# A change to a kernel

A Trainium2 kernel in Tile. Each change is traced through the code before it is run; then its result is given, and at the end why.

## The inputs

From the reference program:

~~~python
D_MODEL = 1024
BATCH = 1
SEQ = 2048
DEPTH = 1
DEC_BATCH = 1
DEC_SEQ = 64
PAST_LEN = 512
CHUNK = 64
D_MIX = D_MODEL
SSM_WIDTH = D_MIX // 2
SSM_GROUP = 16
SSM_GROUPS = SSM_WIDTH // SSM_GROUP
SSM_STATE = 64
SSM_BLOCK = 128
ATTN_WIDTH = D_MIX - SSM_WIDTH
HEAD_DIM = 64
N_HEADS = ATTN_WIDTH // HEAD_DIM
Q_BLOCK = 128
ATTN_SCALE = HEAD_DIM ** -0.5
NORM_EPS = 1e-6
IN_WIDTH = 2 * SSM_WIDTH + 4 * ATTN_WIDTH + N_HEADS
IN_SPLITS = [SSM_WIDTH, 2 * SSM_WIDTH, 2 * SSM_WIDTH + ATTN_WIDTH, 2 * SSM_WIDTH + 2 * ATTN_WIDTH,
             2 * SSM_WIDTH + 3 * ATTN_WIDTH, 2 * SSM_WIDTH + 4 * ATTN_WIDTH]
kernel_name = 'hymba_s5_fox_stream_step'
~~~

The reference program's inputs, by name, type and shape:

~~~text
x_prompt: float32 [1, 2048, 1024]
x_sample: float32 [1, 64, 1024]
cache_k: float32 [1, 1, 512, 8, 64]
cache_v: float32 [1, 1, 512, 8, 64]
cache_logf: float32 [1, 1, 512, 8]
state_ssm_re: float32 [1, 1, 32, 64]
state_ssm_im: float32 [1, 1, 32, 64]
c_prompt: float32 [1, 1024]
c_sample: float32 [1, 1024]
w_ada: float32 [1, 1024, 3072]
b_ada: float32 [1, 3072]
norm_g: float32 [1, 1024]
w_in: float32 [1, 1024, 3080]
b_f: float32 [1, 8]
q_norm_g: float32 [1, 64]
k_norm_g: float32 [1, 64]
ssm_log_dt: float32 [1, 32]
ssm_a_re: float32 [1, 32, 64]
ssm_a_im: float32 [1, 32, 64]
ssm_b_re: float32 [1, 32, 64, 16]
ssm_b_im: float32 [1, 32, 64, 16]
ssm_c_re: float32 [1, 32, 16, 64]
ssm_c_im: float32 [1, 32, 16, 64]
ssm_d: float32 [1, 32, 16]
w_glu: float32 [1, 512, 512]
b_glu: float32 [1, 512]
w_out: float32 [1, 1024, 1024]
~~~

## The kernel

This version passes the check below. Parts that the changes do not touch are left out, as marked.

~~~python
import math
from contextlib import ExitStack
from types import SimpleNamespace
import concourse.bass as bass
import concourse.tile as tile
from concourse import mybir
F32 = mybir.dt.float32
F32R = mybir.dt.float32r
BF16 = mybir.dt.bfloat16
AF = mybir.ActivationFunctionType
ALU = mybir.AluOpType
AX = mybir.AxisListType
PSUM = bass.MemoryType.PSUM
DRAM = bass.MemoryType.DRAM
P = 128
D = 1024
KT = D // P
SEQ = 2048
DEC = 64
NT = SEQ + DEC
PAST = 512
G = 32
NS = 64
PG = 16
SW = 512
H = 8
# ... lines 27 to 29 left out
NEG = -1e30
PI = math.pi
TC = 8
NCH = SEQ // TC
NCS = DEC // TC
# ... lines 35 to 42 stand in the diff
AHEAD = 2000
GATE_AT = 1
SETUP_AT = 3
LOGF_AT = 7
S5_STEPS = 3
# ... lines 48 to 55 left out
R_A1 = (110.25, 200)
R_GLU = (24, 62)
R_CST = (200, 207.75)
class Region:
    def __init__(self, nc, *segs, bufs=1):
        self.nc = nc
        self.segs = []
        self.add(segs)
        self.bufs = bufs
        self.rings = {}
    def add(self, segs):
        self.segs += [[int(1024 * a), int(1024 * b)] for a, b in segs]
    def take(self, n):
        for s in self.segs:
            if s[1] - s[0] >= n:
                s[0] += n
# ... lines 72 to 78 stand in the diff
        if key not in self.rings:
            self.ring(key, -(-n // 32) * 32, bufs or self.bufs)
        size, i, slots, made = self.rings[key]
        self.rings[key][1] += 1
        assert n <= size
        at = slots[i % len(slots)]
        if (at, n, dtype) not in made:
            made[at, n, dtype] = self.nc.alloc_sbuf_tensor_at(
                "%s_%d_%d" % (key, at, len(made)), [P, math.prod(shape[1:])], dtype, offset=SBUF + at).ap()
        return shaped(made[at, n, dtype], shape, dtype)
class Banks:
    def __init__(self, mem, *banks):
        self.banks = [mem[b] for b in banks]
    def tile(self, shape, dtype, name=None, tag=None):
        t = self.hold()
        self.free(t)
        return shaped(t[:, :math.prod(shape[1:])], shape, dtype)
    def hold(self):
        return self.banks.pop(0)
    def free(self, t):
        self.banks.append(t)
# ... lines 100 to 108 left out
def Step(tc, a, o, ctx):
    nc = tc.nc
    V, S, PL, PE = nc.vector, nc.scalar, nc.gpsimd, nc.tensor
    def pool(name, bufs=1, space=None, es=ctx, **kw):
        if space is not None:
            kw["space"] = space
        return es.enter_context(tc.tile_pool(name=name, bufs=bufs, **kw))
    def bc(ap, shape):
        return ap.to_broadcast(shape)
    def padd(out, x, y, op=ALU.add):
        PL.tensor_tensor(out, x, y, op=op)
# ... lines 120 to 125 left out
    k_p = o["k_p"][0, 0].rearrange("t h d -> t (h d)")
    v_p = o["v_p"][0, 0].rearrange("t h d -> t (h d)")
    k_s = o["k_s"][0, 0].rearrange("t h d -> t (h d)")
    v_s = o["v_s"][0, 0].rearrange("t h d -> t (h d)")
    ck = a["cache_k"][0, 0].rearrange("t h d -> t (h d)")
    cv = a["cache_v"][0, 0].rearrange("t h d -> t (h d)")
# ... lines 132 to 136 left out
    dram = pool("dram", 1, DRAM)
    u_d = dram.tile([NT, SW], F32, name="u_d")
    q_d = dram.tile([NT, SW], F32, name="q_d")
    z_d = dram.tile([D, NT], F32, name="z_d")
    ys_d = dram.tile([NT, SW], F32, name="ys_d")
    ma_d = dram.tile([SW, NT], F32, name="ma_d")
# ... lines 143 to 150 stand in the diff
    PL.affine_select(out=ident, in_=ident, compare_op=ALU.not_equal, fill=1.0, base=0,
                     pattern=[[-1, P]], channel_multiplier=1)
    identr = cst.tile([P, P], F32R, name="identr")
    V.tensor_copy(identr, ident)
    identb = cst.tile([P, P], BF16, name="identb")
    V.tensor_copy(identb, ident)
    ones = cst.tile([P, P], F32, name="ones")
    V.memset(ones, 1.0)
    triu = cst.tile([P, P], F32, name="triu")
    PL.memset(triu, 1.0)
    PL.affine_select(out=triu, in_=triu, compare_op=ALU.is_ge, fill=0.0, base=0,
                     pattern=[[1, P]], channel_multiplier=-1)
    mskf = tmp.tile([P, P], F32, name="mskf")
    V.memset(mskf, 0.0)
    PL.affine_select(out=mskf, in_=mskf, compare_op=ALU.is_ge, fill=NEG, base=0,
                     pattern=[[-1, P]], channel_multiplier=1)
    m_qk = cst.tile([P, P], BF16, name="m_qk")
    V.tensor_copy(m_qk, mskf)
    mskt = tmp.tile([P, P], F32, name="mskt")
    V.memset(mskt, 0.0)
    PL.affine_select(out=mskt, in_=mskt, compare_op=ALU.is_ge, fill=NEG, base=0,
                     pattern=[[1, P]], channel_multiplier=-1)
    m_kq = cst.tile([P, P], BF16, name="m_kq")
    V.tensor_copy(m_kq, mskt)
    rj = cst.tile([P, P], F32, name="rj")
    PL.memset(rj, 0.0)
    PL.affine_select(out=rj, in_=rj, compare_op=ALU.not_equal, fill=1.0, base=64,
                     pattern=[[-1, P]], channel_multiplier=1)
    PL.affine_select(out=rj, in_=rj, compare_op=ALU.not_equal, fill=-1.0, base=-64,
                     pattern=[[-1, P]], channel_multiplier=1)
    kg = cst.tile([P, HD], F32, name="kg")
    qg = cst.tile([P, HD], F32, name="qg")
    bfb = cst.tile([P, H], F32, name="bfb")
    def params():
        nc.sync.dma_start(bfb, a["b_f"][0].partition_broadcast(P))
        nc.sync.dma_start(kg, a["k_norm_g"][0].partition_broadcast(P))
        nc.sync.dma_start(qg, a["q_norm_g"][0].partition_broadcast(P))
        V.tensor_scalar(qg, qg, HD ** -0.5, None, op0=ALU.mult)
    mhalf = cst.tile([P, 1], F32, name="mhalf")
    V.memset(mhalf, -0.5)
    mcol = cst.tile([P, 52], F32, name="mcol")
    gsc = cst.tile([P, KT, 2], F32, name="gsc")
    shf = cst.tile([P, KT, 2], F32, name="shf")
# ... lines 194 to 200 stand in the diff
            V.tensor_copy(hi, x)
        else:
            S.copy(hi, x)
        if el is V:
            V.tensor_tensor(lo, x, hi, op=ALU.subtract)
        else:
            padd(lo, x, hi, ALU.subtract)
# ... lines 208 to 211 left out
    def table(name):
        seen = [i for i in nc.cur_bb.bb.instructions if isinstance(i, mybir.InstActivation) and i.func in old]
# ... lines 214 to 218 left out
    def logexp(out, x, func, **kw):
        tc.add_manual_dep(S.activation(out, x, func, **kw).ins, both[0].name, nosync)
    both = []
    def mm3(ps, ah, al, bh, bl, first, last):
        PE.matmul(ps, ah, bh, start=first, stop=False)
        PE.matmul(ps, ah, bl, start=False, stop=False)
        PE.matmul(ps, al, bh, start=False, stop=last)
# ... lines 226 to 228 left out
        nc, V, S, PL, PE, a = e.nc, e.V, e.S, e.PL, e.PE, e.a
        self.e = e
        self.sb = sb = Region(e.nc, R_S5C)
        self.wp = Region(e.nc, (R_S5K[0], R_S5U[1] - 4), (18, 36), (54, 72), bufs=4)
        self.ps = Banks(e.psum, 5, 6, 7)
        rows = sb.tile([P, P], F32, name="rows")
# ... lines 235 to 242 left out
        pt = self.ps.tile([P, 512], F32, name="pt")
# ... lines 244 to 249 left out
        V.tensor_scalar(sg, th, 0.5, 0.5, op0=ALU.mult, op1=ALU.add)
# ... lines 251 to 263 left out
        nc, V, S, PL, PE = e.nc, e.V, e.S, e.PL, e.PE
        mt = self.mt
        w = self.wp.tile([P, KT, 512], F32, name="wada")
        for k2 in range(2):
# ... lines 268 to 271 left out
        pm = self.ps.tile([P, 512], F32, name="pm")
# ... lines 273 to 279 left out
            pt = self.ps.tile([P, 512], F32, name="pt")
# ... lines 281 to 286 left out
                pt = self.ps.tile([P, 512], F32, name="pt")
                PE.matmul(pt[:32], self.sel[:, s], ms, start=True, stop=True)
                gt = self.sb.tile([1, 512], F32, name="gt", bufs=2)
# ... lines 290 to 299 left out
class InProj:
# ... lines 301 to 307 left out
        self.ps = Banks(e.psum, 2, 3, 4)
# ... lines 309 to 317 left out
        nc, V, S = e.nc, e.V, e.S
        xs = []
        for t0, r, s in self.tiles(g)[i0:i0 + 2]:
# ... lines 321 to 331 left out
        nc, V, S, PL, PE = e.nc, e.V, e.S, e.PL, e.PE
        hi = self.ht.tile([P, KT, 576], F32R, tag="hi", name="hi")
        lo = self.ht.tile([P, KT, 576], F32R, tag="lo", name="lo")
        self.h[g] = (hi, lo)
        ts = self.tiles(g)
# ... lines 337 to 344 left out
                pt = self.pst.tile([P, 2, 256], F32, tag="tr", name="tr")
# ... lines 346 to 357 left out
        hi, lo = [], []
# ... lines 359 to 372 left out
    def natural(self, kind, part, gs, w=None):
        e = self.e
        nc, V, S, PL, PE = e.nc, e.V, e.S, e.PL, e.PE
        base = {"u": 0, "q": 1024, "k": 1536, "v": 2048}[kind] + 256 * part
        f = kind == "u" and part == 0
        wh, wl, n = w or self.weights([base] + ([3072] if f else []), [256] + ([8] if f else []))
        c0 = 256 * part
        for g in gs:
            hi, lo = self.h[g]
            ts = self.tiles(g)
            for i, (t0, r, s) in enumerate(ts):
                pm = self.ps.tile([P, 512], F32, tag="mm", name="mm")
# ... lines 385 to 392 left out
                else:
# ... lines 394 to 396 left out
                    S.activation(t[:r], pm[:r, :256], AF.Square)
                    V.tensor_reduce(ss[:r], tv, axis=AX.X, op=ALU.add)
                    e.rsq(ss[:r], ss[:r], HD)
                    gw = e.qg if kind == "q" else e.kg
                    V.tensor_tensor(tv, pv, e.bc(ss[:r].unsqueeze(2), [r, 4, HD]), op=ALU.mult)
                    V.tensor_tensor(tv, tv, gw[:r].unsqueeze(1).to_broadcast([r, 4, HD]), op=ALU.mult)
# ... lines 403 to 409 stand in the diff
        wh, wl, n = self.weights([base], [256])
        for g in gs:
            hi, lo = self.h[g]
            for c in range(2):
                row = 256 * part + P * c
                for t0, w in ([(0, 512)] if g < 3 else [(0, 288), (288, 288)]):
                    pm = self.ps.tile([P, 512], F32, tag="mm", name="mm")
                    for k in range(KT):
                        cs = slice(c * P, c * P + P)
                        e.mm3(pm[:, :w], wh[k][:, cs], wl[k][:, cs], hi[:, k, t0:t0 + w], lo[:, k, t0:t0 + w],
                              k == 0, k == KT - 1)
                    th = self.ev.tile([P, 512], F32, tag="th", name="th")
                    if e.both:
                        V.tensor_scalar(th[:, :w], pm[:, :w], -40.0, None, op0=ALU.max)
                        e.logexp(th[:, :w], th[:, :w], AF.Exp, scale=-1.0)
                        e.logexp(th[:, :w], th[:, :w], AF.Ln, bias=1.0)
                        e.logexp(th[:, :w], th[:, :w], AF.Exp, scale=-1.0)
                        V.scalar_tensor_tensor(th[:, :w], th[:, :w], 2.0, pm[:, :w], op0=ALU.mult, op1=ALU.mult)
                    else:
# ... lines 429 to 434 stand in the diff
        sb = self.ev
        lf = e.lf
        ab = sb.tile([P, 17, H], F32, tag="lab", name="lab", bufs=1)
        S.activation(ab, lf, AF.Abs)
        e.logexp(ab, ab, AF.Exp, scale=-1.0)
        e.logexp(ab, ab, AF.Ln, bias=1.0)
        V.scalar_tensor_tensor(lf, lf, 0.0, ab, op0=ALU.min, op1=ALU.subtract)
# ... lines 442 to 447 left out
        for src, n, c0 in ((lf, 16, 0), (cl, 5, 16)):
            w = n * H
            sv = src[:, :n].rearrange("p t h -> p (t h)")
            pc = ps.tile([P, 512], F32, name="pc")
            PE.matmul(pc[:, :w], e.triu, sv, start=True, stop=True)
            pt = ps.tile([P, 512], F32, name="pt")
            PE.matmul(pt[:, :w], e.ones, sv, start=True, stop=True)
            off = sb.tile([P, 16, H], F32, tag="off", name="off", bufs=1)
# ... lines 456 to 467 stand in the diff
        self.cp = Region(e.nc, R_S5C)
        self.kp = Region(e.nc, R_S5K, bufs=2)
        self.wk = Region(e.nc, R_S5W, bufs=2)
        self.up = Region(e.nc, R_S5U, R_X, bufs=2)
        self.ps = Banks(e.psum, 5, 6, 7)
    def setup(self):
        e = self.e
        nc, V, S, PL, PE, a = e.nc, e.V, e.S, e.PL, e.PE, e.a
        cp = self.cp
        sb = Region(e.nc, (R_S5K[0], R_S5U[1]))
        def tl(name, shape, p=sb):
            return p.tile([P] + shape, F32, name=name)
        rows = tl("prow", [4, P])
# ... lines 481 to 488 left out
        pt = self.pst.tile([P, 512], F32, tag="tr", name="tr")
# ... lines 490 to 499 left out
        def ts(out, x, s1, s2=None, op0=ALU.mult, op1=ALU.add):
# ... lines 501 to 509 left out
        S.activation(self.r8, lam, AF.Exp, scale=float(TC))
        ang = tl("ang", [G])
        tt(ang, aim, dt, ALU.mult)
        kk = tl("kk", [G])
        ts(kk, ang, 1.0 / (2 * PI))
        ts(kk, kk, 12582912.0, op0=ALU.add)
# ... lines 516 to 536 left out
        hs = tl("hs", [G])
        S.activation(hs, ang, AF.Sin, scale=0.5)
# ... lines 539 to 565 left out
        r0 = (tl("wa", [G]), tl("wb", [G]))
# ... lines 567 to 637 left out
            pt = self.pst.tile([P, 512], F32, tag="tr", name="tr")
# ... lines 639 to 650 left out
        nc, V, S, PL, PE = e.nc, e.V, e.S, e.PL, e.PE
        gs = slice(GS * s, GS * s + GS)
# ... lines 653 to 661 left out
        pt = self.pst.tile([P, 512], F32, tag="tr", name="tr")
# ... lines 663 to 672 left out
        pt = self.pst.tile([P, 512], F32, tag="tr", name="tr")
# ... lines 674 to 676 left out
        kd = wk.tile([P, 2 * TC - 1, PG], F32, tag="kd", name="kd", bufs=1)
# ... lines 678 to 695 left out
        for eng, out, x, y, op in ((V, co, bi, br, ALU.subtract), (PL, si, br, bi, ALU.add)):
            ov = out[:, :, 0:NCH].rearrange("p g (a b) -> p g a b", b=16)
            tmp = wk.tile(sh, F32, tag="tmp", name="tmp", bufs=1)
# ... lines 699 to 723 left out
        nc, V, S, PL, PE = e.nc, e.V, e.S, e.PL, e.PE
# ... lines 725 to 732 left out
            pt = self.pst.tile([P, 512], F32, tag="tr", name="tr")
# ... lines 734 to 768 left out
        V.tensor_tensor(aa, aa, bb, op=ALU.add)
# ... lines 770 to 772 left out
        nc, V, S, PL, PE = e.nc, e.V, e.S, e.PL, e.PE
# ... lines 774 to 797 left out
    def final(self):
        e = self.e
        nc, V, S, PL, PE = e.nc, e.V, e.S, e.PL, e.PE
# ... lines 801 to 804 left out
        pt = self.pst.tile([P, 512], F32, tag="tr", name="tr")
# ... lines 806 to 808 left out
        V.tensor_copy(xo[:2 * G], pt[:2 * G, :P])
        for s, n in enumerate("ps"):
            nc.sync.dma_start(e.o["re_" + n].rearrange("l b g n -> (l b g) n"), xo[G * s:G * s + G, 0:64])
            nc.sync.dma_start(e.o["im_" + n].rearrange("l b g n -> (l b g) n"), xo[G * s:G * s + G, 64:128])
# ... lines 813 to 896 stand in the diff
        if qt < 4:
            nc.sync.dma_start(qn, e.q_d[512 * qt:512 * qt + 512, c].rearrange("(t p) c -> p t c", p=P))
# ... lines 899 to 949 stand in the diff
        lead = None
        for j, (dst, lhs, rhs) in enumerate(ops):
            with ExitStack() as c:
                if lead is not None:
                    c.enter_context(e.tc.issue_after(lead.ins))
                    c.enter_context(e.tc.high_priority(offset=AHEAD))
                x = e.PE.matmul(dst, lhs, rhs, start=first and j < 2, stop=last and j >= n - 2, skip_group_check=True)
            lead = lead or x
    def attend(self, hp, qt, pieces, q):
# ... lines 959 to 1022 stand in the diff
        e.logexp(w[:, :n], pt[:, :n], AF.Ln, scale=2.0)
        e.logexp(w[:, :n], w[:, :n], AF.Exp, scale=-1.0)
# ... lines 1025 to 1036 stand in the diff
            hp, qt = order[i]
            for kd in kinds(qt):
                if (hp, kd) not in kv:
                    last = max(j for j, t in enumerate(order) if t[0] == hp and kd in kinds(t[1]))
                    kv[hp, kd] = yield from self.keys(hp, kd, last)
            first[i] = [kv[hp, kd] for kd in kinds(qt)], (yield from self.queries(hp, qt, i))
# ... lines 1043 to 1056 stand in the diff
                a = operands(i + 1) if i + 1 < len(order) else iter(())
                n = na[i + 1] if i + 1 < len(order) else 0
                d = b = 0
                for wait in guard(i):
                    yield wait
                    b += not wait
                    while not wait and d < n * b / nb[i]:
                        wait = next(a, None)
                        d += not wait
# ... lines 1066 to 1110 stand in the diff
                    count -= 1
            next(main, None)
            self.cur = i + 1
        for _ in ahead:
            pass
class Glu:
# ... lines 1117 to 1121 left out
    def steps(self):
        e = self.e
        nc, V, S, PL, PE = e.nc, e.V, e.S, e.PL, e.PE
# ... lines 1125 to 1127 left out
        for k in range(0, 4, 2):
            st = wk.tile([P, 2, SW], F32, tag="yn", name="wgs", bufs=1)
            nc.sync.dma_start(st, e.w_glu[P * k:P * k + 256].rearrange("(k p) c -> p k c", p=P))
            e.split(st, wh[:, k:k + 2], wl[:, k:k + 2])
        for t0, w in self.groups:
# ... lines 1133 to 1141 left out
                pt = self.pst.tile([P, 2, 256], F32, tag="tr", name="gtr")
# ... lines 1143 to 1153 left out
            for j in range(2):
# ... lines 1155 to 1160 left out
                for c in range(2):
                    cs = slice((2 * j + c) * P, (2 * j + c + 1) * P)
                    for k in range(4):
                        _, yh, yl = yt[k // 2]
# ... lines 1165 to 1172 left out
                e.logexp(xw, xw, AF.Exp, scale=-1.0)
                e.pmul(xw, xw, yt[j][0][:, :, :w])
                e.pmul(xw, xw, z[:, :, :w])
                nc.sync.dma_start(e.ms_d[256 * j:256 * j + 256, t0:t0 + w].rearrange("(k p) t -> p k t", p=P), xw)
                yield
class Out:
# ... lines 1179 to 1185 stand in the diff
        e = self.e
        for k in range(KT):
            for n in range(2):
                h, l = (self.mem[0].tile([P, 512], F32R, name="o%s%d%d" % (x, k, n)) for x in "hl")
                st = self.mem[0].tile([P, 512], F32, name="ost", bufs=3)
                e.nc.sync.dma_start(st, e.w_out[P * k:P * k + P, 512 * n:512 * n + 512])
# ... lines 1192 to 1194 left out
    def steps(self, tiles):
        e = self.e
        nc, V, S, PL, PE = e.nc, e.V, e.S, e.PL, e.PE
        wk = self.mem[1]
        for i in tiles:
            t0, r, s = (P * i, P, 0) if i < 16 else (SEQ, DEC, 1)
# ... lines 1201 to 1226 left out
def body(tc, a, o):
    with ExitStack() as top:
        e = Step(tc, a, o, top)
        ip = InProj(e)
        s5 = S5(e)
        ip.pst = s5.pst = Banks(e.psum, 0, 1)
# ... lines 1233 to 1241 left out
        kc = {}
        done = [0]
# ... lines 1244 to 1257 left out
        for half in ((0, 1), (2, 3)):
# ... lines 1259 to 1266 left out
            for part in range(10):
# ... lines 1268 to 1270 left out
                if not half[0] and part == SETUP_AT:
                    s5.setup()
                    kc.update({0: s5.consts(0), 1: s5.consts(1)})
                if half[0] and part == LOGF_AT:
                    while done[0] <= NSET:
                        s5_step()
# ... lines 1277 to 1291 stand in the diff
        "c_sample", "w_ada", "b_ada", "norm_g", "w_in", "b_f", "q_norm_g", "k_norm_g", "ssm_log_dt", "ssm_a_re",
        "ssm_a_im", "ssm_b_re", "ssm_b_im", "ssm_c_re", "ssm_c_im", "ssm_d", "w_glu", "b_glu", "w_out"]
_OUTS = [("y_p", (1, SEQ, D)), ("y_s", (1, DEC, D)), ("k_p", (1, 1, SEQ, H, HD)), ("v_p", (1, 1, SEQ, H, HD)),
         ("lf_p", (1, 1, SEQ, H)), ("re_p", (1, 1, G, NS)), ("im_p", (1, 1, G, NS)), ("k_s", (1, 1, DEC, H, HD)),
         ("v_s", (1, 1, DEC, H, HD)), ("lf_s", (1, 1, DEC, H)), ("re_s", (1, 1, G, NS)), ("im_s", (1, 1, G, NS))]
# ... lines 1297 to 1306 left out
    for i, (name, shape) in enumerate(_OUTS):
# ... lines 1308 to 1312 left out
~~~

## The check

Each version is built for the chip and then run in the instruction-level simulator with its race detector on. The run must end, and the outputs must be finite and agree with the reference within bounds. A version can fail by a data race, a semaphore race, a deadlock, NaN or inf, wrong values, a read of memory that it has not written, or a refusal by the build. The simulator fills memory that was never written with NaN and refuses most reads of bytes that still belong to an earlier tile. Tile gives a tile its slot at its first write; tiles of one tag take their slots in the order in which the code first writes them, while other ready work may be reordered; a deadlock over slots is found when the kernel is built.

## Change 1, to the kernel above

~~~diff
--- before.py
+++ after.py
@@ -35,8 +35,7 @@
 GS = 2
 NSET = G // GS
 SBUF = 16512
-BUFS = dict(kn=2, kx=2, qn=2, q1=1, q2=2, sa=4, s1=5, s2=4, kw=8, ks=28, vt=8, p=9)
-LEAD = 60
+LEAD = 25
 PVG = 2
 DIV = 2
 GL = 16
@@ -72,7 +71,7 @@
                 return s[0] - n
         raise ValueError("region too small for %d bytes: %s" % (n, self.segs))
     def ring(self, tag, size, bufs):
-        self.rings[tag] = [size, 0, [self.take(size) for _ in range(bufs)], {}]
+        self.rings.setdefault(tag, [size, 0, [], {}])[2].extend(self.take(size) for _ in range(bufs))
     def tile(self, shape, dtype, name=None, tag=None, bufs=None):
         n = math.prod(shape[1:]) * (2 if dtype == BF16 else 4)
         key = tag or name
@@ -143,8 +142,10 @@
     ms_d = dram.tile([SW, NT], F32, name="ms_d")
     gt_d = dram.tile([2, D], F32, name="gt_d")
     kd_d = dram.tile([NSET, 32 * GS * (2 * TC - 1), PG], F32, name="kd_d")
+    cb_d = dram.tile([H, 21 * P], F32, name="cb_d")
     cst = Region(nc, R_CST)
-    psum = [pool("bank%d" % i, 1, PSUM).tile([P, 512], F32, name="bank%d" % i) for i in range(8)]
+    twin = [pool("twin%d" % i, 1, PSUM).tile([P, 1024], F32, name="twin%d" % i) for i in range(4)]
+    psum = [twin[i // 2][:, 512 * (i % 2):512 * (i % 2) + 512] for i in range(8)]
     tmp = Region(nc, (0, 2))
     ident = cst.tile([P, P], F32, name="ident")
     PL.memset(ident, 0.0)
@@ -194,7 +195,7 @@
     hbg = cst.tile([P, 4], F32, name="hbg")
     lf = cst.tile([P, 17, H], F32, name="lf")
     V.memset(lf, 0.0)
-    cn = cst.tile([P, 21, H, 4], F32R, name="cn")
+    cm = cst.tile([P, H, 21], F32, name="cm")
     def split(x, hi, lo, eh=None, el=None):
         eh = eh or S
         if eh is V:
@@ -403,7 +404,7 @@
                 out_p, out_s = {"u": (e.u_d[:SEQ], e.u_d[SEQ:]), "q": (e.q_d[:SEQ], e.q_d[SEQ:]),
                                 "k": (e.k_p, e.k_s), "v": (e.v_p, e.v_s)}[kind]
                 nc.sync.dma_start(out_p[t0:t0 + r, c0:c0 + 256] if s == 0 else out_s[:, c0:c0 + 256], t[:r])
-    def gates(self, part, gs):
+    def gates(self, part, gs, between=None):
         e = self.e
         nc, V, S, PL, PE = e.nc, e.V, e.S, e.PL, e.PE
         base = (512 if part < 2 else 2560) + 256 * (part % 2)
@@ -429,6 +430,8 @@
                         S.activation(th[:, :w], pm[:, :w], AF.Tanh, scale=0.5)
                         V.scalar_tensor_tensor(th[:, :w], th[:, :w], 1.0, pm[:, :w], op0=ALU.add, op1=ALU.mult)
                     nc.sync.dma_start(e.z_d[row:row + P, 512 * g + t0:512 * g + t0 + w], th[:, :w])
+                    if between:
+                        between()
     def logf(self, ps):
         e = self.e
         nc, V, S, PL, PE = e.nc, e.V, e.S, e.PL, e.PE
@@ -456,12 +459,8 @@
             V.memset(off[:, 0], 0.0)
             for t in range(1, n):
                 V.tensor_tensor(off[:, t], off[:, t - 1], pt[:, (t - 1) * H:t * H], op=ALU.add)
-            cm = sb.tile([P, 16, H], F32, tag="lab", name="cm", bufs=1)
-            V.scalar_tensor_tensor(cm[:, :n], off[:, :n], -1.0, pc[:, :w].rearrange("p (t h) -> p t h", h=H),
-                                   op0=ALU.mult, op1=ALU.subtract)
-            V.tensor_copy(e.cn[:, c0:c0 + n, :, 0], e.bc(e.ones[:, 0:1].unsqueeze(2), [P, n, H]))
-            V.tensor_copy(e.cn[:, c0:c0 + n, :, 1], cm[:, :n])
-            V.tensor_tensor(e.cn[:, c0:c0 + n, :, 2], cm[:, :n], e.cn[:, c0:c0 + n, :, 1], op=ALU.subtract)
+            V.scalar_tensor_tensor(e.cm.rearrange("p h t -> p t h")[:, c0:c0 + n], off[:, :n], -1.0,
+                                   pc[:, :w].rearrange("p (t h) -> p t h", h=H), op0=ALU.mult, op1=ALU.subtract)
 class S5:
     def __init__(self, e):
         self.e = e
@@ -813,84 +812,112 @@
 class Attn:
     def __init__(self, e):
         self.e = e
-        self.mem = Region(e.nc, R_A1, (R_GLU[1], R_A1[0]), (0, R_GLU[0]), bufs=2)
-        for tag, kb in (("kn", 2), ("kx", 4.125), ("qn", 2), ("q1", 4.125), ("q2", 2.125), ("sa", 2), ("s1", 2),
-                        ("s2", 2), ("kw", 0.25), ("ks", 2), ("vt", 2)):
-            self.mem.ring(tag, int(1024 * kb), BUFS[tag])
-        self.taken, self.until, self.cur = {}, {}, 0
-        self.pst, self.pst_, self.po = (Banks(e.psum, *b) for b in ((5, 6, 0, 7, 1), (2, 3), (4,)))
-        V = e.V
-        qc = self.mem.tile([P, 4], F32, name="qc", bufs=1)
-        V.memset(qc, 1.0)
-        V.memset(qc[:, 0:1], 0.0)
-        self.qc = self.mem.tile([P, 4], F32R, name="qcr", bufs=1)
-        V.tensor_copy(self.qc, qc)
-    def claim(self, pool, shape, tag, bufs, last, dtype=F32R):
+        self.mem = mem = Region(e.nc, R_A1, (R_GLU[1], R_A1[0]), (0, R_GLU[0]), bufs=2)
+        mem.ring("kn", 2048, 2)
+        mem.ring("qn", 2048, 2)
+        self.kb = mem.tile([P, 20 * P + DEC], F32R, name="kb", bufs=1)
+        self.mq = [mem.tile([P, 4, 73], F32R, name="mq%d" % hp, bufs=1) for hp in range(4)]
+        for tag, kb, n in (("qs", 2, 6), ("sm", 2, 3), ("pb", 1, 2), ("kw", 0.25, 4), ("vn", 0.5, 2), ("cw", 0.5, 2),
+                           ("cb", 4, 3), ("vt", 2, 2), ("ks", 2, 13), ("cb", 4, 3), ("vt", 2, 5), ("ks", 2, 5),
+                           ("p", 4, 5), ("acc", 4, 2)):
+            mem.ring(tag, int(1024 * kb), n)
+        self.taken, self.until, self.cur, self.seen = {}, {}, 0, 0
+        self.given = []
+        self.pst, self.po = (Banks(e.psum, *b) for b in ((4, 5, 6), (7,)))
+        self.st = 0
+    def bias(self):
+        e = self.e
+        nc, V, S, PE = e.nc, e.V, e.S, e.PE
+        zero = self.mem.tile([P, 512], F32, tag="kn", name="zero")
+        V.memset(zero, 0.0)
+        one = self.mem.tile([P, 8], F32, tag="cw", name="one")
+        V.memset(one, 1.0)
+        at = self.mem.rings["ks"][2]
+        tmp = Region(e.nc, (at[0] / 1024, at[0] / 1024 + 20))
+        cx = tmp.tile([P, 21, P], F32R, name="cx")
+        for t in range(0, 21, 4):
+            n = min(4, 21 - t)
+            V.tensor_copy(cx[:, t:t + n], zero.rearrange("p (t c) -> p t c", c=P)[:, :n])
+        ct = tmp.tile([P, 2, P], F32, name="ct")
+        cf = e.cm.rearrange("p h t -> p (h t)")
+        pt = self.pst.tile([P, 512], F32, tag="tr", name="tr")
+        PE.transpose(pt[:, :P], cf[:, :P], e.ident)
+        PE.transpose(pt[:21 * H - P, P:2 * P], cf[:, P:], e.ident)
+        V.tensor_copy(ct[:, 0], pt[:, :P])
+        V.tensor_copy(ct[:21 * H - P, 1], pt[:21 * H - P, P:2 * P])
+        rows = e.cb_d.rearrange("h (t p) -> (h t) p", p=P)
+        nc.sync.dma_start(rows[:P], ct[:, 0])
+        nc.sync.dma_start(rows[P:], ct[:21 * H - P, 1])
+        for h in range(2):
+            V.tensor_copy(cx[:, :, 64 * h], e.bc(one[:, 0:1], [P, 21]))
+            c = e.cm.rearrange("p (a b) t -> p t a b", b=2)[:, :, :, h]
+            hi, lo = (cx[:, :, 64 * h + 1:64 * h + 9].rearrange("p t (a b) -> p t a b", b=2)[:, :, :, i] for i in range(2))
+            V.tensor_copy(hi, c)
+            V.tensor_tensor(lo, c, hi, op=ALU.subtract)
+        for t in range(0, 21, 4):
+            n = min(4, 21 - t)
+            pt = self.pst.tile([P, 512], F32R, tag="tr", name="trr")
+            for i in range(n):
+                PE.transpose(pt[:, i * P:i * P + P], cx[:, t + i], e.identr)
+            w = min(512, 20 * P + DEC - t * P)
+            S.copy(self.kb[:, t * P:t * P + w], pt[:, :w])
+        for hp, m in enumerate(self.mq):
+            V.tensor_copy(m, zero[:, :292].rearrange("p (t c) -> p t c", t=4))
+            for h in range(2):
+                V.tensor_copy(m[:, :, 64 * h + 2 * hp + 1:64 * h + 2 * hp + 3], one.rearrange("p (t c) -> p t c", t=4))
+        for _ in range(3):
+            V.tensor_copy(self.mem.tile([P, 512], F32R, tag="sm", name="sm"), zero)
+    def claim(self, shape, tag, last, dtype=F32R):
+        bufs = len(self.mem.rings[tag][2])
         n = self.taken.get(tag, 0)
-        while self.until.get((tag, n % bufs), -1) >= self.cur:
+        while self.until.get((tag, n % bufs), -1) >= (self.seen if tag[0] == "c" else self.cur):
             yield True
         self.taken[tag] = n + 1
         self.until[tag, n % bufs] = last
-        return pool.tile(shape, dtype, name=tag, bufs=bufs)
+        return self.mem.tile(shape, dtype, tag=tag, name=tag)
     def slots(self, tag):
         n, _, at, _ = self.mem.rings[tag]
         return [(o / 1024, (o + n) / 1024) for o in at]
-    def unused(self, tag, per):
-        at = self.slots(tag)
-        used = {(3 * per + i) % len(at) for i in range(per)}
-        return [x for i, x in enumerate(at) if i not in used]
-    def tp(self, src, rows, cols, nt, dst, eng):
-        e = self.e
-        pt = self.pst.tile([P, 512], F32R, tag="tr", name="trr")
+    def spare(self, *tags):
+        new = [x for tag in tags for i, x in enumerate(self.slots(tag))
+               if self.until[tag, i] < (self.seen if tag[0] == "c" else self.cur) and x not in self.given]
+        self.given += new
+        return new
+    def turned(self, x, nt, rows, hi, lo):
+        e = self.e
+        pt = self.pst.tile([P, 512], F32, tag="tr", name="tr")
         for t in range(nt):
-            e.PE.transpose(pt[:cols, t * P:t * P + rows], src(t), e.identr[:rows, :rows])
+            e.PE.transpose(pt[:, t * P:t * P + rows], x[:rows, t], e.ident[:rows, :rows])
         w = (nt - 1) * P + rows
-        if eng is e.S:
-            e.S.copy(dst[:cols, :w], pt[:cols, :w])
-        else:
-            e.V.tensor_copy(dst[:cols, :w], pt[:cols, :w])
+        e.S.copy(hi[:, :w], pt[:, :w])
+        e.V.tensor_tensor(lo[:, :w], pt[:, :w], hi[:, :w], op=ALU.subtract)
     def keys(self, hp, kind, last):
         e = self.e
         nc, V, S, PL = e.nc, e.V, e.S, e.PL
         c = slice(hp * P, hp * P + P)
-        nt, rows = (1, DEC) if kind == "n" else (4, P)
+        new = kind == "n"
+        nt, rows = (1, DEC) if new else (4, P)
+        w = nt * rows
+        t0 = 20 if new else 16 if kind == "c" else 4 * kind
         kn = self.mem.tile([P, 4, P], F32, tag="kn", name="kn")
-        if kind == "n":
-            vt = yield from self.claim(self.mem, [P, 1, P], "vn", 2, last, F32)
-        else:
-            vt = yield from self.claim(self.mem, [P, 4, P], "vt", BUFS["vt"], last, F32)
-        if kind == "n":
+        vt = yield from self.claim([P, nt, P], "vn" if new else "vt", last, F32)
+        if new:
             nc.sync.dma_start(kn[:rows, 0], e.k_s[:, c])
             nc.sync.dma_start(vt[:rows, 0], e.v_s[:, c])
-            t0 = 20
         else:
-            kd, vd, t0 = (e.ck, e.cv, 16) if kind == "c" else (e.k_p, e.v_p, 4 * kind)
-            r0 = 0 if kind == "c" else 512 * kind
+            kd, vd, r0 = (e.ck, e.cv, 0) if kind == "c" else (e.k_p, e.v_p, 512 * kind)
             nc.sync.dma_start(kn, kd[r0:r0 + 512, c].rearrange("(t p) c -> p t c", p=P))
             nc.sync.dma_start(vt, vd[r0:r0 + 512, c].rearrange("(t p) c -> p t c", p=P))
-        kx = self.mem.tile([P, 4, 2, 132], F32R, tag="kx", name="kx")
-        kv = kn[:rows, :nt].rearrange("p t (h d) -> p t h d", h=2)
-        V.tensor_copy(kx[:rows, :nt, :, 64:128], kv)
-        e.padd(kx[:rows, :nt, :, 0:64], kv, kx[:rows, :nt, :, 64:128], ALU.subtract)
-        V.tensor_copy(kx[:rows, :nt, :, 128:131], e.cn[:rows, t0:t0 + nt, 2 * hp:2 * hp + 2, 0:3])
-        res = []
-        for h in range(2):
-            kk = []
-            for _ in range(2):
-                if kind == "n":
-                    kk.append((yield from self.claim(self.mem, [P, 64], "kw", BUFS["kw"], last)))
-                else:
-                    kk.append((yield from self.claim(self.mem, [P, 512], "ks", BUFS["ks"], last)))
-            k1, k2 = kk
-            self.tp(lambda t: kx[:rows, t, h, 0:128], rows, P, nt, k1, S)
-            yield
-            self.tp(lambda t: kx[:rows, t, h, 64:131], rows, 67, nt, k2, S)
-            yield
-            res.append((k1, k2))
-        return res, vt, nt, rows, kind
+        cb = yield from self.claim([P, 2, w], "cw" if new else "cb", last, F32)
+        nc.sync.dma_start(cb, e.cb_d[2 * hp:2 * hp + 2, t0 * P:t0 * P + w].partition_broadcast(P))
+        hi = yield from self.claim([P, w], "kw" if new else "ks", last)
+        lo = yield from self.claim([P, w], "kw" if new else "ks", last)
+        self.turned(kn, nt, rows, hi, lo)
+        yield
+        return hi, lo, vt, cb, self.kb[:, t0 * P:], nt, rows, kind
     def queries(self, hp, qt, i):
         e = self.e
-        nc, V, S, PL, PE = e.nc, e.V, e.S, e.PL, e.PE
+        nc = e.nc
         c = slice(hp * P, hp * P + P)
         nt = 4 if qt < 4 else 1
         qn = self.mem.tile([P, 4, P], F32, tag="qn", name="qn")
@@ -899,51 +926,42 @@
         else:
             nc.sync.dma_start(qn[:64, 0], e.q_d[SEQ:NT, c])
             nc.sync.dma_start(qn[64:128, 0], e.q_d[SEQ:NT, c])
-        q1 = self.mem.tile([P, 4, 2, 132], F32R, tag="q1", name="q1", bufs=1)
-        q2 = self.mem.tile([P, 4, 2, 68], F32R, tag="q2", name="q2")
-        qv = qn[:, :nt].rearrange("p t (h d) -> p t h d", h=2)
-        V.tensor_copy(q1[:, :nt, :, 0:64], qv)
-        V.tensor_copy(q1[:, :nt, :, 64:128], qv)
-        V.tensor_copy(q1[:, :nt, :, 128:131], self.qc[:, 0:3].unsqueeze(1).unsqueeze(1).to_broadcast([P, nt, 2, 3]))
-        e.padd(q2[:, :nt, :, 0:64], qv, q1[:, :nt, :, 0:64], ALU.subtract)
-        V.tensor_copy(q2[:, :nt, :, 65:67], self.qc[:, 1:3].unsqueeze(1).unsqueeze(1).to_broadcast([P, nt, 2, 2]))
-        out = []
-        for h in range(2):
-            s1 = yield from self.claim(self.mem, [P, 512], "s1", BUFS["s1"], i)
-            sa = self.mem.tile([P, 512], F32R, tag="sa", name="sa", bufs=4)
-            self.tp(lambda t: q1[:, t, h, 0:128], P, P, nt, s1, S)
-            yield
-            self.tp(lambda t: q1[:, t, h, 64:131], P, 67, nt, sa, S)
-            yield
-            out.append((s1, sa))
-        return out, q2
+        hi = yield from self.claim([P, 512], "qs", i)
+        lo = yield from self.claim([P, 512], "qs", i)
+        self.turned(qn, nt, P, hi, lo)
+        yield
+        return hi, lo
     def maxima(self, hp, qt, i, pieces, q):
         e = self.e
         nc, V, S, PL, PE = e.nc, e.V, e.S, e.PL, e.PE
         nt = 4 if qt < 4 else 1
-        q1, q2 = q
         pm = self.mem.tile([P, 4, 2, 4], F32, tag="pm", name="pm")
-        out = []
+        for t in range(nt):
+            ts = slice(t * P, t * P + P)
+            for pi, (kh, kl, vt, cb, kb, kt, rows, kind) in enumerate(pieces):
+                n = (t + 1) * P if kind == qt else (kt - 1) * P + rows
+                ps = [self.pst.tile([P, 512], F32, tag="ap", name="ap") for _ in range(2)]
+                ops = [(ps[h][:, :n], q[0][64 * h:64 * h + 64, ts], kh[64 * h:64 * h + 64, :n]) for h in range(2)]
+                if kind == qt or kind == "n":
+                    w = min(n, rows)
+                    ops += [(ps[h ^ m][:, n - w:n], e.identb[64 * h:64 * h + 64], e.m_qk[64 * h:64 * h + 64, :w])
+                            for m in range(2) for h in range(2)]
+                self.pairs(ops, True, True)
+                for h in range(2):
+                    b = self.mem.tile([P, 512], BF16, tag="pb", name="pb")
+                    V.tensor_tensor_reduce(b[:, :n], ps[h][:, :n], cb[:, h, :n], 1.0, NEG, ALU.add, ALU.max,
+                                           accum_out=pm[:, t, h, pi:pi + 1])
+                yield
+        m = self.mq[hp]
         for h in range(2):
-            s1, sa = q1[h]
-            for t in range(nt):
-                for pi, (ks, vt, kt, rows, kind) in enumerate(pieces):
-                    diag = kind == qt or kind == "n"
-                    n = (t + 1) * P if kind == qt else (kt - 1) * P + rows
-                    ps = self.pst.tile([P, 512], F32, tag="ap", name="ap")
-                    PE.matmul(ps[:, :n], sa[:67, t * P:t * P + P], ks[h][1][:67, :n], start=True, stop=not diag)
-                    if diag:
-                        w = min(n, P) if kind == qt else rows
-                        PE.matmul(ps[:, n - w:n], e.identb, e.m_qk[:, :w], start=False, stop=True)
-                    V.tensor_reduce(pm[:, t, h, pi:pi + 1], ps[:, :n], axis=AX.X, op=ALU.max)
-                    yield
-        V.tensor_reduce(q2[:, :nt, :, 64], pm[:, :nt, :, :len(pieces)], axis=AX.X, op=ALU.max, negate=True)
-        for h in range(2):
-            s2 = yield from self.claim(self.mem, [P, 512], "s2", BUFS["s2"], i)
-            self.tp(lambda t: q2[:, t, h, 0:67], P, 67, nt, s2, S)
-            yield
-            out.append((q1[h][0], s2))
-        return out
+            V.tensor_reduce(m[:, :nt, 64 * h], pm[:, :nt, h, :len(pieces)], axis=AX.X, op=ALU.max, negate=True)
+        sm = yield from self.claim([P, 512], "sm", i)
+        pt = self.pst.tile([P, 512], F32R, tag="tr", name="trr")
+        for t in range(nt):
+            PE.transpose(pt[:73, t * P:t * P + P], m[:, t], e.identr)
+        S.copy(sm[:73, :nt * P], pt[:73, :nt * P])
+        yield
+        return q[0], q[1], sm
     def pairs(self, ops, first, last):
         e = self.e
         n = len(ops)
@@ -959,64 +977,63 @@
         e = self.e
         nc, V, S, PL, PE = e.nc, e.V, e.S, e.PL, e.PE
         nq = 512 if qt < 4 else P
+        qh, ql, sm = q
         po = self.po.tile([P, 512], F32, tag="o", name="o")
         z = self.mem.tile([P, 512], F32, tag="z", name="z")
         nz = nq if qt < 4 else DEC
         nc.sync.dma_start(z[:, :nz], e.z_d[512 + P * hp:640 + P * hp, 512 * qt:512 * qt + nz])
-        blocks = []
-        for ks, vt, kt, rows, kind in pieces:
-            for t in range(kt):
-                blocks.append((ks, vt, t, rows, kind))
+        blocks = [(piece, t) for piece in pieces for t in range(piece[5])]
         nb = len(blocks)
-        acc = [[None, None], [None, None]]
+        acc = [None, None]
         sums = []
         group, opened = [], False
-        for i, (ks, vt, t, rows, kind) in enumerate(blocks):
+        for i, ((kh, kl, vt, cb, kb, kt, rows, kind), t) in enumerate(blocks):
             diag = kind == qt or kind == "n"
             c0 = t * P if kind == qt else 0
             n = nq - c0
             kc = slice(t * P, t * P + rows)
-            ptl = []
-            for h in range(2):
-                ps = self.pst_.tile([P, 512], F32, tag="st", name="st")
-                PE.matmul(ps[:rows, :n], ks[h][0][:, kc], q[h][0][:, c0:nq], start=True, stop=False)
-                PE.matmul(ps[:rows, :n], ks[h][1][:67, kc], q[h][1][:67, c0:nq], start=False, stop=not diag)
-                if diag:
-                    PE.matmul(ps[:rows, :P], e.identb[:rows, :rows], e.m_kq[:rows], start=False, stop=True)
-                p = self.mem.tile([P, 512], F32, tag="p", name="p", bufs=BUFS["p"])
-                e.logexp(p[:rows, :n], ps[:rows, :n], AF.Exp)
-                ptl.append(p)
-                whole = not c0 and rows == P
-                j = 0 if not whole or i % DIV == 0 or (i == nb - 1 and acc[h][1] is None) else 1
-                if i == 0:
-                    acc[h][0] = p
-                elif j == 1 and acc[h][1] is None:
-                    acc[h][1] = p
+            ps = self.twin()
+            ops = []
+            for a, b in ((kb, sm), (kh, qh), (kl, qh), (kh, ql)):
+                for h in range(2):
+                    hs = slice(64 * h, 64 * h + 64)
+                    ops.append((ps[:rows, h, :n], a[hs, kc], b[hs, c0:nq]))
+            if diag:
+                ops += [(ps[:rows, h ^ m, :P], e.identb[64 * h:64 * h + 64, :rows], e.m_kq[64 * h:64 * h + 64])
+                        for m in range(2) for h in range(2)]
+            self.pairs(ops, True, True)
+            p = self.mem.tile([P, 2, 512], F32, tag="p", name="p")
+            e.logexp(p[:rows, :, :n], ps[:rows, :, :n], AF.Exp)
+            whole = not c0 and rows == P
+            j = 0 if not whole or i % DIV == 0 or (i == nb - 1 and acc[1] is None) else 1
+            if i == 0:
+                acc[0] = p
+            elif j == 1 and acc[1] is None:
+                acc[1] = p
+            else:
+                x = acc[j]
+                if i < 5 and not any(x is y for y in sums):
+                    y = self.mem.tile([P, 2, 512], F32, tag="acc", name="acc")
+                    sums.append(y)
+                    if not whole:
+                        V.tensor_copy(y[:, :, :nq], x[:, :, :nq])
+                        x = y
+                    acc[j] = y
                 else:
-                    x = acc[h][j]
-                    if i < 5 and not any(x is y for y in sums):
-                        y = self.mem.tile([P, 512], F32, name="acc%d" % j)
-                        sums.append(y)
-                        if not whole:
-                            V.tensor_copy(y[:, :nq], x[:, :nq])
-                            x = y
-                        acc[h][j] = y
-                    else:
-                        y = x
-                    (V if j == 0 else PL).tensor_tensor(y[:rows, c0:nq], x[:rows, c0:nq], p[:rows, :n], op=ALU.add)
-            group.append((i, vt, t, rows, c0, n, ptl))
+                    y = x
+                (V if j == 0 else PL).tensor_tensor(y[:rows, :, c0:nq], x[:rows, :, c0:nq], p[:rows, :, :n], op=ALU.add)
+            group.append((vt, t, rows, c0, n, p))
             if len(group) == PVG or i == nb - 1:
-                order = group if not qt and group[0][0] == 0 else group[::-1]
-                self.pairs([(po[64 * h:64 * h + 64, gc:nq], gv[:gr, gt, 64 * h:64 * h + 64], gp[h][:gr, :gn])
-                            for gi, gv, gt, gr, gc, gn, gp in order for h in (1, 0)], not opened, i == nb - 1)
+                order = group if not qt and i < PVG else group[::-1]
+                self.pairs([(po[64 * h:64 * h + 64, gc:nq], gv[:gr, gt, 64 * h:64 * h + 64], gp[:gr, h, :gn])
+                            for gv, gt, gr, gc, gn, gp in order for h in (1, 0)], not opened, i == nb - 1)
                 opened = True
                 group = []
             yield
-        pt = self.pst_.tile([P, 512], F32, tag="st", name="sum")
-        for h in range(2):
-            if acc[h][1] is not None:
-                PL.tensor_tensor(acc[h][0][:, :nq], acc[h][0][:, :nq], acc[h][1][:, :nq], op=ALU.add)
-        self.pairs([(pt[64 * h:64 * h + 64, :nq], e.ones[:, :64], acc[h][0][:, :nq]) for h in (1, 0)], True, True)
+        pt = self.twin()[:, 0]
+        if acc[1] is not None:
+            PL.tensor_tensor(acc[0][:, :, :nq], acc[0][:, :, :nq], acc[1][:, :, :nq], op=ALU.add)
+        self.pairs([(pt[64 * h:64 * h + 64, :nq], e.ones[:, :64], acc[0][:, h, :nq]) for h in (1, 0)], True, True)
         n = nq if qt < 4 else DEC
         cols = slice(512 * qt, 512 * qt + n)
         w = self.mem.tile([P, 512], F32, tag="w", name="w")
@@ -1025,12 +1042,16 @@
         V.tensor_tensor(z[:, :n], po[:, :n], z[:, :n], op=ALU.mult)
         e.pmul(w[:, :n], w[:, :n], z[:, :n])
         nc.sync.dma_start(e.ma_d[P * hp:P * hp + P, cols], w[:, :n])
-    def run(self, glu, out):
-        order = []
+    def twin(self):
+        self.st ^= 1
+        return self.e.twin[self.st].rearrange("p (h q) -> p h q", h=2)
+    def start(self):
+        self.order = order = []
         for hp in range(4):
             qts = [4, 0, 1, 2, 3]
             order += [(hp, qt) for qt in (qts if hp % 2 == 0 else qts[:1] + qts[:0:-1])]
-        kv, ready, first = {}, {}, {}
+        kv, first = {}, {}
+        self.ready = ready = {}
         def kinds(qt):
             return ["c", "n"] if qt == 4 else list(range(qt + 1))
         def operands(i):
@@ -1043,14 +1064,15 @@
         def guard(i):
             pieces, q = first[i]
             ready[i] = pieces, (yield from self.maxima(*order[i], i, pieces, q))
+            self.seen = i + 1
         na, nb, seen = [], [], set()
         for hp, qt in order:
             new = [kd for kd in kinds(qt) if (hp, kd) not in seen]
             seen.update((hp, kd) for kd in new)
-            na.append(4 * len(new) + 4)
-            nb.append((8 * (qt + 1) if qt < 4 else 4) + 2)
-        total = [4 * qt + 4 if qt < 4 else 5 for _, qt in order]
-        steps = sum(na) + sum(nb)
+            na.append(len(new) + 1)
+            nb.append((4 * (qt + 1) if qt < 4 else 2) + 1)
+        self.total = [4 * qt + 4 if qt < 4 else 5 for _, qt in order]
+        self.steps = sum(na) + sum(nb)
         def preps():
             yield from operands(0)
             for i in range(len(order)):
@@ -1066,45 +1088,43 @@
                         if not wait:
                             yield
                 yield from a
-        gen = preps()
-        done = blk = count = 0
-        def advance(n):
-            nonlocal done
-            while done < n:
-                if next(gen, None):
-                    break
-                done += 1
+        self.gen = preps()
+        self.done = 0
+    def advance(self, n):
+        while self.done < n:
+            if next(self.gen, None):
+                break
+            self.done += 1
+    def run(self, glu, out):
+        order, total = self.order, self.total
+        blk = count = 0
         glu.pst = self.pst
         ahead = glu.steps()
         over = False
         per = glu.nsteps / (sum(total[:GL]) - 8)
         for i, (hp, qt) in enumerate(order):
-            while i not in ready:
-                assert not next(gen, None)
-                done += 1
+            while i not in self.ready:
+                assert not next(self.gen, None)
+                self.done += 1
             if i == GL:
                 for _ in ahead:
                     pass
-                out.mem[0].add([R_GLU] + self.unused("ks", 20) + self.unused("vt", 5))
+                out.mem[0].add([R_GLU] + self.spare("ks", "vt", "cb") + self.slots("kn"))
                 ahead = out.weights()
                 per = 1
                 count = 0
-            if i == GL:
-                out.mem[0].add(self.slots("kn") + self.slots("kx"))
-            if i >= 18 and not over and next(gen, "end") == "end":
+            if i >= 18 and not over and next(self.gen, "end") == "end":
                 for _ in ahead:
                     pass
-                last = [self.mem.rings["ks"][2][(self.taken["ks"] - n) % BUFS["ks"]] for n in range(8, 0, -1)]
-                out.mem[1].add(self.slots("qn") + self.slots("q1") + self.slots("q2") + self.slots("sa")
-                          + [(o / 1024, o / 1024 + 2) for o in last])
+                out.mem[1].add(self.slots("qn") + self.spare("ks", "vt", "cb", "qs", "sm"))
                 ahead = out.steps(range(15, 11, -1))
                 per = 1
                 over = True
-            main = self.attend(hp, qt, *ready[i])
+            main = self.attend(hp, qt, *self.ready[i])
             for b in range(total[i]):
                 next(main)
                 blk += 1
-                advance(LEAD + (steps - LEAD) * blk / sum(total))
+                self.advance(LEAD + (self.steps - LEAD) * blk / sum(total))
                 count += per
                 while count >= 1:
                     next(ahead, None)
@@ -1179,7 +1199,7 @@
     def __init__(self, e):
         self.e = e
         self.mem = [Region(e.nc), Region(e.nc)]
-        self.ps = Banks(e.psum, 5, 6, 0, 7, 1)
+        self.ps = Banks(e.psum, 4, 5, 6)
         self.oh = {}
         self.gate = {}
     def weights(self):
@@ -1277,15 +1297,20 @@
                     s5.final()
                     e.both.append(e.table("natural_log_exp_and_others"))
                     ip.logf(s5.ps)
+                    at = Attn(e)
+                    at.bias()
+                    at.start()
                 if part < 6:
                     ip.natural("kvq"[part // 2], part % 2, half)
                 else:
-                    ip.gates(part - 6, half)
+                    ip.gates(part - 6, half, (lambda: at.advance(at.done + 2)) if half[0] and part > LOGF_AT else None)
                 if half[0]:
                     for _ in range(S5_STEPS):
                         s5_step()
         out = Out(e)
-        Attn(e).run(Glu(e), out)
+        at.run(Glu(e), out)
+        for b in (0, 1, 2, 3, 7):
+            out.ps.free(e.psum[b])
         for _ in out.steps([16] + list(range(11, -1, -1))):
             pass
 _INS = ["x_prompt", "x_sample", "cache_k", "cache_v", "cache_logf", "state_ssm_re", "state_ssm_im", "c_prompt",
~~~

### Trace

1. The hunks, in order.
 - Constants: `BUFS` goes and `LEAD` becomes 25. `ring` may now extend a tag with more slots.
 - Setup: `cb_d` [8, 2688] in DRAM is added. PSUM becomes four `twin` tiles of 1024 columns, with `psum[i]` as half views. `cn` becomes `cm` [P, 8, 21].
 - `gates` gains `between`, called after each z store. `logf` writes `cm`.
 - `Attn.__init__` gets new rings, `kb`, `mq`, banks 4, 5, 6 for `pst` and 7 for `po`. `bias`, `claim`, `spare`, `turned`, `keys`, `queries` and `maxima` are new or rewritten.
 - `attend` works on both heads in a twin of two banks, with `p` and `acc` [P, 2, 512]. `run` is split into `start`, `advance` and `run`. `Out.ps` uses 4, 5, 6. `body` builds `Attn` at part 7 and advances it inside gates.

2. `cm` layout. `cf` column h*21+t is turned into 168 rows: 128 plus 40, matching `rows[:P]` and `rows[P:]`. `logf` writes t 0..15 and 16..20 before `at.bias()`. In `cx`, column 64h is one and columns 64h+1+2a and +2 are hi and lo of head 2a+h. `mq` puts ones at 64h+2hp+1 and +2, and the negated maximum at 64h. Closed.

3. Are `sm` rows 73 to 127 written before `b[hs, c0:nq]` reads them? `for _ in range(3)` zeroes all three `sm` slots, and the later copy writes only rows 0..72. Closed. `kb` receives 5*512+64 = 2624 columns, its full width.

4. Does the direct `tile` call on `cw` in `bias` break `claim`? The ring index runs one ahead of `taken`. Both advance together modulo 2, so each claim still maps to a fixed slot. `spare` never names `cw`. Closed.

5. Space in `Attn`. The segments are 110.25..200 (89.75 KiB), 62..110.25 and 0..24. In bytes:
 - kn 4096, qn 4096, kb 10496, mq 4*1184 = 4736
 - qs 12288, sm 6144, pb 2048, kw 1024, vn 1024, cw 1024
 - cb 12288, vt 4096, ks 26624

 The sum is 89984 of 91904, so 1920 bytes remain. `take` uses the first segment that fits. The fourth cb (4096) therefore goes to 62..66, the other two to 66..74, and vt slots 2 to 6 to 74..84. The five ks go to 84..94 and four p to 94..110. The fifth p, acc, z and w go to 0..24 and total 20 KiB. Everything fits, so the build has room.

6. Who else owns 62..110.25 while `at.advance` runs? Formerly `Attn` was built after all projections; now it claims operands during parts 8 and 9. `gates` reads `hi[:, k, ...]` and `lo[:, k, ...]` of `self.h[g]`, each [P, 8, 576] F32R = 18432 bytes, exactly 18 KiB. In the second half groups 2 and 3 are both live, so there are four such tiles. The construction of `ht` is left out. The Ada staging `wp` borrows (18, 36) and (54, 72), exactly two 18 KiB slots. That fits hi slots at 0 and 18 and lo slots at 36 and 54, the second of each tag being unused at that time. Group 3 then has hi at 18..36 and lo at 54..72.

7. Does the fourth cb get written before the last read of group 3? Steps are counted by hand.
 - `operands(0)` is c, n, queries: steps 1 to 3.
 - `guard(0)` yields at 4, 6, 8, with `operands(1)` (keys 0, queries) at 5 and 7.
 - `guard(1)` has nb 5: yields at 9, 11, 12, 14, 15, with `operands(2)` at 10 (keys 1, vt slot 2 at 74..76) and 13.
 - `guard(2)` has nb 9: yield at 16, then 0 < 2*1/9 starts `operands(3)`, where keys of kind 2 give step 17.

 The cb claims are c, 0, 1, 2, so kind 2 takes cb slot 3, at 62..66. No wait stops it: `until` has no entry for that slot, so -1 >= `self.seen` is false. The queries needed by then use qs pairs 0 to 5, with no wait before the keys.

8. Step 17 against the gates loop. Part 8 calls `between` six times: two for g=2, four for g=3. Part 9 does so again. Each call adds two steps, so steps 17 and 18 fall in call 9. That is part 9, g=3, c=0, t0=0. Still to come are (c=0, t0=288), (c=1, t0=0) and (c=1, t0=288).

 The DMA `nc.sync.dma_start(cb, e.cb_d[...].partition_broadcast(P))` writes 62..66, which is bytes 8192..12287 of the lo tile at 54. At 2304 bytes per k that is k=3 (part), k=4 and k=5 (part). Dependency tracking orders the DMA after earlier reads and before later ones; it cannot restore the data. Later `mm3` calls multiply `wh` by cumulative log-forget values instead of small remainders. z rows of part 9 for group 3 become finite but wrong, and `attend` multiplies them into `ma_d`. vt slots 2 and 3 at 74..78 also land early, perhaps on weights; that placement is left out.

9. PSUM during early steps. `ip.ps` has 2, 3, 4 and `at.pst` has 4, 5, 6. Each `ps` in `maxima` is written and read before its yield, and each `mm` is drained before `between`. No accumulation group is open across a switch. Closed.

10. Diagonal masks: ops go (row half 0 to ps0), (1 to ps1), (0 to ps1), (1 to ps0). Adjacent matmuls from different row tiles write one bank. The Trainium skill's PSUM page says such writes must be kept apart by software and can raise a collision. Queue order alone does not close this. It is a real hazard, and whether it shows depends on overlap being modelled.

11. Handing over at i=16: all keys of hp 3 are claimed by then. Live are 8 ks, 4 vt and 4 cb. Free are 20+6+8 KiB, plus 38 of `R_GLU` and 4 of kn, 76 in all, against 64+6 for `Out.weights`. Closed.

12. Weighing. The overwrite of live projection input (steps 7, 8) follows from program order on every schedule, given the `ht` placement inferred from `wp`. The row-tile bank sharing of step 10 is a possible second fault, dependent on timing. The forecast is finite but wrong values, from the gate rows of the last part.

Verdict before the run: it gives wrong values (chance of passing: 27 in 100).

### Result

The version failed with a data race.

~~~text
PsumBankConflict: PSUM bank conflict (core 0): PE WRITE(twin2_77) and the earlier PE WRITE(twin2_77) both use PSUM bank 5, partitions 0-31, and nothing orders them: the earlier instruction is PE instruction #4654 and engine PE is only synchronized with PE instructions through #4626. PSUM collision: two Tensor Engine matmuls from different row tiles (stationary operands at SBUF partitions 0 and 64, tiling mode 64x128) write the same PSUM bank quadrant (partitions 0-127 and 0-127) without ordering. The PE array runs different row tiles of one tiling mode concurrently; on trn2 this is NRT error 1004 (PSUM_COLLISION) at 4 or more fp32 columns per matmul and silently wrong sums at 1-2 columns.
Prior Instruction I-7817 :  PE Matmult out=[dt.float32@twin2_77_set+512:[[1024, 128], [1, 64]]] in=[dt.bfloat16@m_qk_207104_0_101_set:[[128, 64], [1, 64]], dt.bfloat16@identb_205824_0_89_set:[[128, 64], [1, 128]]] start_tensor_calc=False stop_tensor_calc=False tile_size=(64, 128) tile_position=(0, 0) ldweights=False 
Current Instruction I-7820 :  PE Matmult out=[dt.float32@twin2_77_set+512:[[1024, 128], [1, 64]]] in=[dt.bfloat16@m_qk_207104_0_101_set+8192:[[128, 64], [1, 64]], dt.bfloat16@identb_205824_0_89_set+8192:[[128, 64], [1, 128]]] start_tensor_calc=False stop_tensor_calc=True tile_size=(64, 128) tile_position=(64, 0) ldweights=False  update:S[PE_49]+=5
~~~

## Trying a fix

Step 10 found it. The 64 columns mark piece `"n"` in `maxima`: I-7817 is the `m=0, h=0` mask matmul, I-7820 the `m=1, h=1` one, both into `ps[0]`, bank 5. Each mask needs one 128-row matmul per bank; `attend` repeats the slip.

~~~diff
--- before.py
+++ after.py
@@ -945,6 +945,5 @@
                 if kind == qt or kind == "n":
                     w = min(n, rows)
-                    ops += [(ps[h ^ m][:, n - w:n], e.identb[64 * h:64 * h + 64], e.m_qk[64 * h:64 * h + 64, :w])
-                            for m in range(2) for h in range(2)]
+                    ops += [(ps[h][:, n - w:n], e.identb, e.m_qk[:, :w]) for h in range(2)]
                 self.pairs(ops, True, True)
                 for h in range(2):
@@ -1000,6 +999,5 @@
                     ops.append((ps[:rows, h, :n], a[hs, kc], b[hs, c0:nq]))
             if diag:
-                ops += [(ps[:rows, h ^ m, :P], e.identb[64 * h:64 * h + 64, :rows], e.m_kq[64 * h:64 * h + 64])
-                        for m in range(2) for h in range(2)]
+                ops += [(ps[:rows, h, :P], e.identb[:, :rows], e.m_kq) for h in range(2)]
             self.pairs(ops, True, True)
             p = self.mem.tile([P, 2, 512], F32, tag="p", name="p")
~~~

Each bank now takes 64-row products from one row tile only, then one 128-row mask matmul in another tiling mode. The sum is unchanged, and `pairs` still starts and stops both banks. The new risk is that mode change inside a group. The overwrite of steps 7 and 8 should not follow: a first write to overlapping bytes waits for the earlier tile's last use. Faults in `attend`, not yet reached, remain possible. Chance of passing: 70 in 100.

The patched version read memory that it had not written, or went out of bounds.

~~~text
RuntimeError: Attempt to read data for sbuf tensor lo_55296_1_377 (id: 63) accessed memory that's potentially conflicting with
  - cb_63488_3_8086 (line 85, 
~~~

### A second try, on top of the first

The first fault no longer shows; another that it hid does, and the forecast was wrong to dismiss it. The message, cut after `line 85`, names `lo_55296`, 54 KiB, and `cb_63488`, 62 KiB. That is step 8: at step 17 `keys` of kind 2 claims the fourth `cb`, which lies inside group 3's 18 KiB `lo`, while `gates` still has products to read. `vt` slots 2 and 3, at 74 to 78 KiB, are claimed as early. The ring order sets it off: 13 `ks` slots take the first segment, but the 24 early steps claim 8 `ks`, 4 `cb` and 4 `vt`. A repair must put exactly those in `R_A1`; capping `advance` would drop the early work.

~~~diff
--- before.py
+++ after.py
@@ -819,5 +819,5 @@
         self.mq = [mem.tile([P, 4, 73], F32R, name="mq%d" % hp, bufs=1) for hp in range(4)]
         for tag, kb, n in (("qs", 2, 6), ("sm", 2, 3), ("pb", 1, 2), ("kw", 0.25, 4), ("vn", 0.5, 2), ("cw", 0.5, 2),
-                           ("cb", 4, 3), ("vt", 2, 2), ("ks", 2, 13), ("cb", 4, 3), ("vt", 2, 5), ("ks", 2, 5),
+                           ("cb", 4, 4), ("vt", 2, 4), ("ks", 2, 8), ("cb", 4, 2), ("vt", 2, 3), ("ks", 2, 10),
                            ("p", 4, 5), ("acc", 4, 2)):
             mem.ring(tag, int(1024 * kb), n)
~~~

The early rings now take 87936 of 91904 bytes; one later `vt` slot fits too, leaving 1920 for `pm`. Totals per tag stay 6, 7 and 18, and the later slots still fill 62 to 110 KiB. `cx` and `ct` need 11776 of the 16384 bytes in the first eight `ks` slots. No fifth `cb` is claimed, since queries for index 3 wait on `qs`. The risks are left-out tiles still live high in `R_A1`, and `attend`, not yet run. Chance of passing: 70 in 100.

The patched version passed the check.

The passing run confirms the two patches together, though not on a chip; the `attend` hunk and the moved `vt` slots were not tested alone. They cure both faults, giving up only the split of masks over row tiles. "Each mask needs one 128-row matmul" overclaims: ordering the halves would also do. "must put exactly those" is false: a fifth `vt` slot fits, and a cap on `advance` would drop only part.

## Why change 1 failed

The deciding rule for the first fault is on the Trainium skill's PSUM page: different row tiles may not write one bank quadrant together, and software must order them. Before the change each mask was a single matmul outside the row-tile split, so queue order sufficed. A chip is harmed: the page measures error 1004 at 4 or more columns.

The second fault follows from placing tiles by offset. Where such tiles overlap, the first writes keep program order. The later tile waits for uses of the earlier one that the code has already issued. With tiles placed by `alloc_sbuf_tensor_at`, as here, a read of the earlier tile that the code issues after that write is not served: its bytes have gone to the later tile. Until the change, program order protected these lines, because `Attn(e).run(...)` stood after the loop over the projections.

The trace in hindsight. Step 10 found the first fault, but left it as dependent "on overlap being modelled", and step 12 ranked it below an inference. The PSUM page already states the rule and its measured error, and `ps[h ^ m]` shows the crossing with no wait between; that should have led. Step 10 cited the adjacent pair on `ps1`; the message names the pair on `ps[0]`, j=2 and j=5.

The overwrite of steps 7 and 8 was real too, only hidden: the run after the first try names the very pair of tiles, and confirms where step 6 inferred that `lo` lies. What step 8 forecast, finite but wrong values, was not seen: the simulator refuses the read instead. Whether the early `vt` slots at 74 to 78 KiB also struck live bytes no run shows. In the patched version they have moved.

Two counts in the trace are wrong without changing its outcome. Step 7's "`qs` pairs 0 to 5" are slots 0 to 5, which make three pairs. Step 11 counts four live `cb`, but `guard` sets `self.seen = i + 1` together with `ready[i]`, so at i=16 the `cb` of kind 3, last used at index 16, is already spare; more room is free than it says.

To carry over. When matmuls are split over row tiles, list the row tile and the PSUM bank of every write, within one accumulation group and across groups; writes from two different row tiles of one tiling mode into one bank quadrant can collide unless something orders them, and TensorE queue order alone does not. When work placed by offset is moved earlier, count its claims against every tile that the code still reads later.
